# A change to a kernel

A Trainium2 kernel in Tile. Each change is traced through the code before it is run; then its result is given, and at the end why.

## The inputs

From the reference program:

~~~python
D_MODEL = 1024
BATCH = 1
SEQ = 256
DEPTH = 2
EPS = 1e-6
HEAD_DIM = 64
A_Q_HEADS = 8
A_KV_HEADS = 2
A_GROUP = A_Q_HEADS // A_KV_HEADS
WINDOW = 128
N_BUCKETS = 32
MAX_DISTANCE = 128
B_HEADS = 8
B_DK = 64
B_DV = 64
B_CONV = 4
CHUNK = 64
A_Q_W = A_Q_HEADS * HEAD_DIM
A_KV_W = A_KV_HEADS * HEAD_DIM
B_QK_W = B_HEADS * B_DK
B_V_W = B_HEADS * B_DV
B_QKV_W = 2 * B_QK_W + B_V_W
AB_SIZES = (A_Q_W, A_KV_W, A_KV_W, B_QKV_W, B_V_W, B_HEADS, B_HEADS)
AB_IN = sum(AB_SIZES)
AB_OUT = A_Q_W + B_V_W
LRU_WIDTH = D_MODEL
LRU_BLOCKS = 8
LRU_BW = LRU_WIDTH // LRU_BLOCKS
LRU_CONV = 4
LRU_C = 8.0
SC_WIDTH = D_MODEL // 2
SC_CONV = 3
CD_SIZES = (LRU_WIDTH, LRU_WIDTH, SC_WIDTH, SC_WIDTH, SC_WIDTH)
CD_IN = sum(CD_SIZES)
CD_OUT = LRU_WIDTH + SC_WIDTH
D_FF = 2816
N_EXPERTS = 8
TOP_K = 2
D_FF_EXPERT = 3584
N_EVEN = (DEPTH + 1) // 2
N_ODD = DEPTH // 2
kernel_name = 'hybrid_swa_deltanet_rglru_shortconv_moe'
~~~

The reference program's inputs, by name, type and shape:

~~~text
x: float32 [1, 256, 1024]
c: float32 [1, 1024]
rel_bias: float32 [32, 8]
ada_w: float32 [2, 1024, 6144]
ada_b: float32 [2, 6144]
norm_mix_w: float32 [2, 1024]
norm_ffn_w: float32 [2, 1024]
final_norm_w: float32 [1024]
ab_w_in: float32 [1, 1024, 2832]
attn_sinks: float32 [1, 8]
dn_conv_w: float32 [1, 4, 1536]
dn_a_log: float32 [1, 8]
dn_dt_bias: float32 [1, 8]
dn_norm_w: float32 [1, 64]
ab_w_out: float32 [1, 1024, 1024]
ffn_w_gate: float32 [1, 1024, 2816]
ffn_w_up: float32 [1, 1024, 2816]
ffn_w_down: float32 [1, 2816, 1024]
cd_w_in: float32 [1, 1024, 3584]
lru_conv_w: float32 [1, 4, 1024]
lru_conv_b: float32 [1, 1024]
lru_gate_a_w: float32 [1, 8, 128, 128]
lru_gate_a_b: float32 [1, 1024]
lru_gate_x_w: float32 [1, 8, 128, 128]
lru_gate_x_b: float32 [1, 1024]
lru_lambda: float32 [1, 1024]
sconv_w: float32 [1, 3, 512]
cd_w_out: float32 [1, 1536, 1024]
moe_router_w: float32 [1, 1024, 8]
moe_router_b: float32 [1, 8]
moe_w_gate: float32 [1, 8, 1024, 3584]
moe_w_up: float32 [1, 8, 1024, 3584]
moe_w_down: float32 [1, 8, 3584, 1024]
~~~

## The kernel

This version passes the check below. Parts that the changes do not touch are left out, as marked.

~~~python
import itertools
from contextlib import ExitStack
import numpy as np
import concourse.bass as bass
import concourse.tile as tile
from concourse import mybir
F32 = mybir.dt.float32
F32R = mybir.dt.float32r
BF16 = mybir.dt.bfloat16
I32 = mybir.dt.int32
AF = mybir.ActivationFunctionType
ALU = mybir.AluOpType
AX = mybir.AxisListType
PSUM = bass.MemoryType.PSUM
P = 128
T = 256
D = 1024
# ... lines 18 to 20 left out
NE = 8
NCH = FFE // 512
ORDER = 'qqqvqvvvkkaagaagttgttttttg'
PUMP = [8, 1, 3, 3, 4, 4, 0]
NF = 4
HALF = 64
# ... lines 27 to 35 stand in the diff
for _k, _n in COLS.items():
    COFF[_k] = (_o, _o + _n)
    _o += _n
NCOL = _o
CONSTS = dict(ident=128, stri=128, slot=128, rev8=8, ones=128,
# ... lines 41 to 47 left out
def shape_constants():
# ... lines 49 to 53 left out
    def put(name, a):
        out[:, KOFF[name][0]:KOFF[name][1]] = a
    put('ident', p == f)
    put('bones', p // 64 == f // 64)
    put('tri64', (p // 64 == f // 64) & (p <= f))
    put('stri', p < f)
    put('id64', s == c64)
    put('mneg', np.where(s <= c64, 0.0, -1e30))
    put('m8d', (s // 8 == c64 // 8) & (s < c64))
    put('mb8', (s // 16 == c64 // 16) & (s // 8 < c64 // 8))
# ... lines 64 to 70 stand in the diff
    return out
def t5_bucket(dist):
    import math
    d = np.maximum(dist, 0)
    large = 16 + (np.log(np.maximum(d, 1) / 16) / math.log(128 / 16) * 16).astype(np.int32)
    return np.where(d < 16, d, np.minimum(large, 31)).astype(np.int32)
def layout(i):
    f = {k: np.asarray(v) for k, v in i.items()}
    A = {}
    A['x'] = f['x'].reshape(2, P, D).transpose(1, 0, 2)
# ... lines 81 to 127 left out
class K:
# ... lines 129 to 136 left out
    def kc(self, name):
        a, b = KOFF[name]
        return self.konst[:, a:b] if b <= NKEEP else self.konst0[:, a - NKEEP:b - NKEEP]
    def late(self):
        nc, A = self.nc, self.A
# ... lines 142 to 152 stand in the diff
        a, b = src.shape[1:]
        for i in range(n):
            z = slice(a * b // n * i, a * b // n * (i + 1))
            self.nc.sync.dma_start(t[:, z], src.rearrange("p a b -> p (a b)")[:, z])
        return t[:, :a * b].rearrange("p (a b) -> p a b", a=a)
    def split(self, src):
        a, b = src.shape[1:]
# ... lines 160 to 163 left out
        hv = hi[:, :a * b].rearrange("p (a b) -> p a b", a=a)
        lv = lo[:, :a * b].rearrange("p (a b) -> p a b", a=a)
        self.nc.scalar.copy(hv, src)
# ... lines 167 to 172 left out
    def halves(self, src, by):
# ... lines 174 to 181 left out
        mm(ps, lh, rh, start=first, stop=False)
        mm(ps, lh, rl, start=False, stop=False)
        mm(ps, ll, rh, start=False, stop=last)
    def ada_col(self, l, j, dst, plus1):
        nc = self.nc
        for u in range(4):
            raw = self.raw(self.A['adaw'][l * 24 + j * 4 + u])
            for h in range(2):
                q = 2 * u + h
                junk = self.ap.tile([P, D], BF16, name="ajunk", bufs=1)
                nc.vector.scalar_tensor_tensor(junk, raw[:, h], 1.0, self.crow, op0=ALU.mult, op1=ALU.mult,
                                               accum_out=dst[:, q:q + 1])
# ... lines 194 to 219 left out
            ps = self.psm.tile([P, 4, P], F32, name="ms")
            for q in range(4):
                nc.tensor.transpose(ps[:, q], v[:, h * 4 + q:h * 4 + q + 1].to_broadcast([P, P]), self.kc('ident'))
            nc.scalar.copy(dst[:, h * 512:h * 512 + 512], ps.rearrange("p q c -> p (q c)"))
    def table(self, f, after):
        self.nc.scalar.activation(self.dum, after, f, bias=self.one, scale=0.0)
    def rstd(self, pool, junk=None):
        nc = self.nc
        ss = pool.tile([P, 4], F32, name="ss")
        for t in range(2):
            for h in range(2):
                hs = slice(h * 512, h * 512 + 512)
                j = pool.tile([P, 512], F32, name="junk", tag="cv", bufs=2) if junk is None else junk
                nc.scalar.activation(j, self.x[:, t, hs], AF.Square, accum_out=ss[:, 2 * t + h:2 * t + h + 1])
        r = pool.tile([P, 2], F32, name="rstd")
        nc.vector.tensor_tensor(r, ss[:, 0:4:2], ss[:, 1:4:2], op=ALU.add)
        nc.scalar.activation(r, r, AF.Sqrt, bias=self.eps, scale=1.0 / D)
        nc.vector.reciprocal(r, r)
        return r
# ... lines 239 to 256 left out
                nc.tensor.transpose(ps[:, t * P:(t + 1) * P], xs[t][:, k * P:(k + 1) * P], self.kc('ident'))
# ... lines 258 to 267 left out
            ps = self.psp.tile([P, 2, T], F32, name="pj", bufs=3)
# ... lines 269 to 276 left out
        hs = slice(h * 512, h * 512 + 512)
# ... lines 278 to 287 left out
        nc.scalar.activation(e, a, AF.Exp, scale=-1.0)
# ... lines 289 to 299 left out
    def mixer_ab(self, xT, wk, g1, Ac2, shc2):
        nc, A = self.nc, self.A
        kc = self.kc
        ident, bones = kc('ident'), kc('bones')
# ... lines 304 to 310 left out
            cv = wk.tile([P, 4, T], F32, name="cv", tag=tag, bufs=2 if tag == "cv" else 1)
# ... lines 312 to 346 left out
            ps = self.psp.tile([P, 512], F32, name="pj", bufs=3)
# ... lines 348 to 367 left out
        for _ in gk:
# ... lines 369 to 377 left out
                ps = self.psp.tile([P, 2, 256], F32, name="pj", bufs=3)
# ... lines 379 to 390 left out
        oT = []
# ... lines 392 to 408 left out
                pm = pms[kv, t] = wk.tile([P, 4, nk], F32, name="pm", tag=f"pm{t}")
                for i2 in range(0, 4, 2):
                    lg = self.psp.tile([P, 2, nk], F32, name="pj", bufs=3)
# ... lines 412 to 434 left out
                pT = wk.tile([P, 2, 4, P], F32, name="pT", bufs=1)
                for s in range(t + 1):
                    pp = self.psp.tile([P, 4, P], F32, name="pj", bufs=3)
# ... lines 438 to 440 left out
                po = self.psp.tile([P, 4, P], F32, name="pj", bufs=3)
# ... lines 442 to 533 left out
        for hh, ps in enumerate(pair(kn, kn)):
# ... lines 535 to 624 left out
        def turn(src, dsts):
            for t in range(2):
                kt = cb()
                for hp in range(4):
                    nc.tensor.transpose(kt.rearrange("p (q e) d -> p q (e d)", e=2)[:, hp],
                                        src[:, hp, t * P:(t + 1) * P], ident)
                for dst, v in dsts:
                    nc.vector.tensor_tensor(dst[:, t].rearrange("p q (e d) -> p (q e) d", e=2), kt,
                                            v[:, t * 8:t * 8 + 8, None].to_broadcast(H3), op=ALU.mult)
# ... lines 634 to 642 left out
        for hh, ps in enumerate(pair(kn, qn)):
# ... lines 644 to 686 left out
        Sd, last = None, None
# ... lines 688 to 711 left out
                S = wk.tile([P, 4, 64], F32, name="S", tag="S", bufs=4)
# ... lines 713 to 729 left out
        nc.vector.tensor_scalar(self.sp4, self.softplus_small(wk, nl, [P, 8], "sl"), 4.0, None, op0=ALU.mult)
        oThi, oTlo = oT
        for t in range(2):
# ... lines 733 to 735 left out
            ss = wk.tile([P, 8], F32, name="oss", bufs=2)
# ... lines 737 to 743 left out
            for b in range(4):
                nc.tensor.transpose(ps[:, b], of[:, b * P:(b + 1) * P], ident)
            ts_ = slice(t * P, (t + 1) * P)
            nc.scalar.copy(oThi[:, 4:8, ts_], ps)
            nc.vector.tensor_tensor(oTlo[:, 4:8, ts_], ps, oThi[:, 4:8, ts_].bitcast(F32), op=ALU.subtract)
        self.ada_row(0, 2, g1)
        self.fine = False
        accs = [self.psp.tile([P, 512], F32, name="pj", bufs=3) for _ in range(3)]
        accs.append(self.psm.tile([P, 512], F32, name="ms"))
        steps = self.out_proj('abo', 4, oT, g1, wk, accs)
        for i in range(4):
            if i == 2:
                self.fine = False
            if i == 2:
                self.ada_col(0, 4, Ac2, self.col('nf', 0, 8))
# ... lines 759 to 765 stand in the diff
            self.mm3(accs[t * 2 + h], (oT[0][:, k, ts_], oT[1][:, k, ts_]), (hv[:, 0, hs], lv[:, 0, hs]),
                     k == 0, k == nblk * 2 - 1)
        for b in range(nblk - 1):
            for kk, (hv, lv) in self.halves(self.A[name][b], 'k'):
                for t in range(2):
                    for h in range(2):
                        part(b * 2 + kk, t, h, hv, lv)
            yield
        ws = list(self.halves(self.A[name][nblk - 1], 'k'))
        for t in range(2):
            for h in range(2):
# ... lines 777 to 782 stand in the diff
        with tc.tile_pool(name="psd", bufs=1, space=PSUM, reuse_waits="tile") as psd, \
                tc.tile_pool(name="psg", bufs=3, space=PSUM, reuse_waits="tile") as psg:
            accs = [psd.tile([P, 512], F32, name=f"dn{i}") for i in range(4)]
            pend = None
            def down(hT, src, s):
                dn = self.split(src)
                for t in range(2):
                    ts_ = slice(t * P, (t + 1) * P)
                    for h in range(2):
                        hs = slice(h * 512, h * 512 + 512)
                        self.mm3(accs[t * 2 + h], (hT[0][:, ts_], hT[1][:, ts_]), (dn[0][:, 0, hs], dn[1][:, 0, hs]),
                                 s == 0, s == 21)
            for c in range(11):
                gu = [self.raw(A['fgu'][c, g]) for g in range(2)]
                rd = self.raw(A['fdn'][c])
                for s in range(2):
                    ps = psg.tile([P, 2, T], F32, name="gu")
                    cs = slice(s * P, (s + 1) * P)
                    for gi in range(2):
                        hv, lv = self.split(gu[gi][:, :, cs])
                        for k in range(8):
                            self.mm3(ps[:, gi], (hv[:, k], lv[:, k]), (xT[0][:, k], xT[1][:, k]), k == 0, k == 7)
                    hs_ = wk.tile([P, T], F32, name="hs", bufs=2)
# ... lines 806 to 809 left out
                    hl = wk.tile([P, T], F32R, name="hlo", bufs=2)
# ... lines 811 to 822 left out
    def mixer_cd(self, xT, oT, wk):
# ... lines 824 to 826 left out
        tt = wk.tile([P, 8, T], F32, name="lt", tag="lt")
        ii = wk.tile([P, 8, T], F32, name="li", tag="li")
        W2 = [P, 2, T]
        def run(b0, n, sink):
            for _ in self.proj_chan([A['cdw'][b0 + v] for v in range(n)], xT, sink):
                if b0 >= 8:
                    pump()
# ... lines 834 to 894 left out
        def put(k0, full):
            nc.scalar.copy(oh[:, k0:k0 + 2], full)
            nc.vector.tensor_tensor(ol[:, k0:k0 + 2], full, oh[:, k0:k0 + 2].bitcast(F32), op=ALU.subtract)
# ... lines 898 to 914 left out
        def yc_sink(u, ps):
# ... lines 916 to 918 left out
            put(2 * u, gy)
        for _ in between:
            pass
        run(4, 4, yc_sink)
        self.table(AF.Sqrt, oh[:, 7, 0:1].bitcast(F32))
        return oh, ol
    def route_weights(self, pool):
        nc = self.nc
        self.rw = pool.tile([P, 8, 8], F32, name="rw")
        nc.scalar.dma_start(self.rw, self.A['rw'])
        self.arw = pool.tile([P, 8, 8], F32, name="arw")
        nc.vector.tensor_tensor(self.arw, self.rw, self.A2c[:, :, None].to_broadcast([P, 8, 8]), op=ALU.mult)
        ps = self.psm.tile([P, 512], F32, name="ms")
        for k in range(8):
# ... lines 933 to 972 stand in the diff
        cand = lg
        for i in range(2):
            nc.vector.tensor_reduce(m[:, i], cand, axis=AX.X, op=ALU.max)
            sc = wk.tile(S, F32, name="score")
            nc.vector.tensor_tensor(sc, cand, m[:, i, :, None].to_broadcast(S), op=ALU.is_equal)
            nc.vector.tensor_tensor(sc, sc, rev, op=ALU.mult)
            ix = wk.tile([P, 2], F32, name="ix")
            nc.vector.tensor_reduce(ix, sc, axis=AX.X, op=ALU.max)
            nc.vector.tensor_tensor(sel[:, i], rev, ix[:, :, None].to_broadcast(S), op=ALU.is_equal)
# ... lines 982 to 989 stand in the diff
        nc.tensor.matmul(ps[:, 16:32], kc('ones'), mf, start=True, stop=True)
        nc.tensor.matmul(ps[:, 0:16], kc('stri'), mf, start=True, stop=True)
        tot = wk.tile(S, F32, name="tot")
        nc.vector.tensor_copy(tot, ps[:, 16:32].rearrange("p (t e) -> p t e", t=2))
        cnt = wk.tile([P, 8], F32, name="cnt")
        nc.vector.tensor_tensor(cnt, tot[:, 0], tot[:, 1], op=ALU.add)
        Q = [P, 8, 8]
        r8 = kc('rev8')
# ... lines 998 to 1000 left out
        nc.vector.tensor_tensor(ge, key[:, :, None].to_broadcast(Q), key[:, None, :].to_broadcast(Q), op=ALU.is_ge)
        nge = wk.tile([P, 8], F32, name="nge")
        nc.vector.tensor_reduce(nge, ge, axis=AX.X, op=ALU.add)
        perm = wk.tile(Q, F32, name="perm")
        nc.vector.tensor_tensor(perm, nge[:, None, :].to_broadcast(Q), r8[:, :, None].to_broadcast(Q), op=ALU.is_equal)
        pe = wk.tile(Q, F32, name="pe")
        nc.vector.tensor_tensor(pe, perm, r8[:, None, :].to_broadcast(Q), op=ALU.mult)
        ie = wk.tile([P, 8], F32, name="ie")
# ... lines 1009 to 1018 stand in the diff
            nc.vector.tensor_tensor(w, src[:, :, None, :].to_broadcast(R), perm[:, None].to_broadcast(R), op=ALU.mult)
# ... lines 1020 to 1029 stand in the diff
        self.table(AF.Silu, e[:, 0:1])
        w = wk.tile([P, 2], F32, name="w1")
        nc.vector.tensor_scalar(w, e, 1.0, None, op0=ALU.add)
        nc.vector.reciprocal(w, w)
        nc.vector.tensor_tensor(e, e, w, op=ALU.mult)
        gate = wk.tile(S, F32, name="gate")
        nc.vector.tensor_tensor(gate, sel[:, 0], w[:, :, None].to_broadcast(S), op=ALU.mult)
        nc.vector.tensor_tensor(sel[:, 1], sel[:, 1], e[:, :, None].to_broadcast(S), op=ALU.mult)
        nc.vector.tensor_tensor(gate, gate, sel[:, 1], op=ALU.add)
        self.gate = placed(gate, 2, "gatep")
        cntf = placed(cnt[:, None, :], 1, "cntp")[:, 0]
# ... lines 1041 to 1043 left out
        nc.vector.tensor_copy(ex[:, 0:NF], cntf[:, 0:NF])
        nc.vector.tensor_scalar(ex[:, NF:], cntf[:, NF:], float(P - HALF), None, op0=ALU.add)
        nc.vector.tensor_reduce(over[:, 8:9], ex, axis=AX.X, op=ALU.max)
        cnti = self.mp.tile([P, 9], I32, name="cnti")
        nc.vector.tensor_copy(cnti, over)
        self.cnti = cnti
        self.g2h = self.mp.tile([P, 512], F32, name="g2h")
# ... lines 1051 to 1121 stand in the diff
        nc.scalar.copy(pT, ps[:, 0:T])
        gs = wk.tile([P, 1], F32, name="gs" + half, bufs=2)
        nc.vector.tensor_copy(gs, ps[:, 256:257])
        X[e] += [pT, gs]
    def moe(self, wk, psg, psd):
# ... lines 1127 to 1136 stand in the diff
        X = {}
# ... lines 1138 to 1143 stand in the diff
            return CAP[chunks[i][0]] == HALF
        def unit(name, i, a):
            u = len(units)
            units.append((name, i, a))
# ... lines 1148 to 1151 left out
        def load(u):
            while len(pend) <= u:
                name, i, a = units[len(pend)]
                e, c = chunks[i]
                src = A[name][bass.ds(self.expert[e], 1), c, a].rearrange("e p k f -> p (e k) f")
                pend.append(self.raw(src, n=2 if len(units) - len(pend) <= 2 else 1))
# ... lines 1158 to 1167 left out
        def proj(name, i):
            e = chunks[i][0]
            for a in range(2):
                for s, j in enumerate(unit(name, i, a)):
                    def step(j=j, a=a, s=s):
                        if a + s == 0:
                            gu[name, i] = psg.tile([P, 512], F32, name="gu")
                        if half(i):
                            w, xf = part(j), X[e][0]
                            for k in range(2):
                                kk = a * 4 + s * 2 + k
# ... lines 1179 to 1182 left out
                        hv, lv = parts.pop(j)
                        xh, xl = X[e][:2]
# ... lines 1185 to 1221 left out
        def turn(i):
            h = st[i]
            ps = self.psp.tile([P, 4, P], F32, name="ms")
            for q in range(2 if half(i) else 4):
                nc.tensor.transpose(ps[:, q], h[:, q * P:(q + 1) * P], ident)
            yield
            if half(i):
                st[i] = wk.tile([P, 2, P], F32, name="hq", bufs=1)
                nc.scalar.copy(st[i], ps[:, 0:2])
                return
            hh = wk.tile([P, 4, P], F32R, name="hh", bufs=1)
            nc.scalar.copy(hh, ps)
            yield
            hl = wk.tile([P, 4, P], F32R, name="hl", bufs=1)
            nc.vector.tensor_tensor(hl, ps, hh.bitcast(F32), op=ALU.subtract)
            st[i] = (hh, hl)
        def scatter(e):
# ... lines 1239 to 1243 left out
            if CAP[e] == HALF:
# ... lines 1245 to 1252 left out
                for t in range(2):
                    for h in range(2):
                        z = slice(h * HALF, h * HALF + HALF)
                        ps = self.psp.tile([P, 512], F32, name="ms")
# ... lines 1257 to 1259 left out
                        xt = self.x[:, t, h * 512:h * 512 + 512]
# ... lines 1261 to 1265 left out
            for h in range(2):
# ... lines 1267 to 1271 left out
                nc.vector.tensor_tensor(yl, y, yh.bitcast(F32), op=ALU.subtract)
                yield
                if h == 0:
                    y = scale(acc[e][1], self.g2[:, 512:])
                    yield
                for t in range(2):
                    ps = self.psp.tile([P, 512], F32, name="ms")
                    nc.tensor.matmul(ps, pT[:, t * P:(t + 1) * P], yh, start=True, stop=False)
                    nc.tensor.matmul(ps, pT[:, t * P:(t + 1) * P], yl, start=False, stop=True)
                    yield
                    nc.vector.tensor_tensor(self.x[:, t, z], self.x[:, t, z], ps, op=ALU.add)
                    yield
        def spread(gen, ts):
# ... lines 1285 to 1291 stand in the diff
            if i:
                t = len(steps) - 1
                spread(turn(i - 1), (t, t + 1, t + 1) if i < n else (t - 2, t - 2, t - 2))
            if i < n:
# ... lines 1296 to 1300 left out
            if i:
                e, c = chunks[i - 1]
                down(i - 1)
                t = len(steps) - 1
                if c == NCH - 1 and i < n:
                    spread(scatter(e), [t + d for d in (SCATTER2 if CAP[e] == HALF else
# ... lines 1307 to 1315 stand in the diff
        for p, j in enumerate(order):
            t = use[j] - LEAD
            if p >= ring:
                t = max(t, use[order[p - ring]])
            make.setdefault(t, []).append(j)
        def refill(t):
            for j in make.get(t, ()):
                parts[j] = self.split(part(j))
        def run(t0, t1):
            for t in range(t0, t1):
                steps[t]()
# ... lines 1327 to 1373 stand in the diff
        top = nc.values_load(self.cnti[0:1, 8:9], min_val=0, max_val=T + P)
        with tc.If(top > P):
# ... lines 1376 to 1383 stand in the diff
                    nc.vector.tensor_copy(gs, ps[:, 256:257])
# ... lines 1385 to 1392 stand in the diff
                    with tc.For_i(0, NCH, 1) as c:
                        hg = []
                        for name in ('mg', 'mu'):
                            p = psg.tile([P, 512], F32, name="gu")
                            for a in range(2):
                                w = self.raw(A[name][bass.ds(self.expert[e], 1), bass.ds(c, 1), a].rearrange("e c p k f -> p (e c k) f"), self.rawp2)
                                for k in range(4):
                                    nc.tensor.matmul(p, xe[:, a * 4 + k], w[:, k], start=a + k == 0, stop=a * 4 + k == 7)
                            hg.append(p)
# ... lines 1402 to 1405 left out
                        p = self.psp.tile([P, 4, P], F32, name="ms")
                        for q in range(4):
                            nc.tensor.transpose(p[:, q], h[:, q * P:(q + 1) * P], ident)
                        hT = wk.tile([P, 4, P], F32, name="ohT", tag="yh", bufs=1)
                        nc.vector.tensor_copy(hT, p)
                        dn = [psg.tile([P, 512], F32, name="gu") for i in range(2)]
# ... lines 1412 to 1424 left out
                            p = self.psp.tile([P, 512], F32, name="ms")
                            nc.tensor.matmul(p, pT[:, t * P:(t + 1) * P], ya[:, hs], start=True, stop=True)
                            nc.vector.tensor_tensor(self.x[:, t, hs], self.x[:, t, hs], p, op=ALU.add)
    def go(self, stop=None):
        tc, nc, A = self.tc, self.nc, self.A
        es = ExitStack()
        with es:
            cp = es.enter_context(tc.tile_pool(name="cp", bufs=1))
# ... lines 1433 to 1436 left out
            self.rawp = es.enter_context(tc.tile_pool(name="rawp", bufs=5))
            self.hlp = es.enter_context(tc.tile_pool(name="hlp", bufs=4))
            self.gps = es.enter_context(ExitStack())
            self.gp = self.gps.enter_context(tc.tile_pool(name="growp", bufs=2))
# ... lines 1441 to 1457 left out
            self.eps = cp.tile([P, 1], F32, name="eps")
# ... lines 1459 to 1461 left out
    def body(self, es, cp, stop):
        tc, nc, A = self.tc, self.nc, self.A
        g1 = self.gp.tile([P, D], F32, name="grow")
        Ac = cp.tile([P, 8], F32, name="Ac", bufs=2)
        shc = cp.tile([P, 8], F32, name="shc", bufs=2)
        with tc.tile_pool(name="xtp", bufs=1, reuse_waits="tile") as self.xtp, tc.tile_pool(name="psm", bufs=1, space=PSUM) as self.psm:
            self.row(self.crow, self.cc)
            with tc.tile_pool(name="wk", bufs=1, reuse_waits="tile") as wk, \
                    tc.tile_pool(name="psp", bufs=3, space=PSUM, reuse_waits="tile") as self.psp:
                Ac2 = cp.tile([P, 8], F32, name="Ac", bufs=2)
                shc2 = cp.tile([P, 8], F32, name="shc", bufs=2)
                first = self.ada_first(Ac, shc)
# ... lines 1474 to 1484 left out
            cp2 = es.enter_context(tc.tile_pool(name="cp2", bufs=1, side="right", reuse_waits="tile"))
            self.n2, self.m2 = 4, 4
            with tc.tile_pool(name="rawpf", bufs=self.n2, side="right", reuse_waits="tile") as self.rawp2, \
                    tc.tile_pool(name="hlpf", bufs=self.m2, side="right", reuse_waits="tile") as self.hlp2, tc.tile_pool(name="wkf", bufs=1, reuse_waits="tile") as wk:
                g2 = self.gp.tile([P, D], F32, name="grow")
                g1b = self.gp.tile([P, D], F32, name="grow")
# ... lines 1491 to 1501 left out
                self.n2, self.m2 = 0, 0
# ... lines 1503 to 1506 left out
        self.n3 = 1
        self.rawp3 = es.enter_context(tc.tile_pool(name="rawp3", bufs=self.n3, side="right", reuse_waits="tile"))
        with tc.tile_pool(name="xtp", bufs=1, reuse_waits="tile") as self.xtp, tc.tile_pool(name="psm", bufs=1, space=PSUM) as self.psm, \
                tc.tile_pool(name="wk", bufs=1, reuse_waits="tile") as wk, \
                tc.tile_pool(name="psp", bufs=3, space=PSUM, reuse_waits="tile") as self.psp:
            oT = [self.xtp.tile([P, 12, T], F32R, name=n) for n in ("ohi", "olo")]
            xT = self.norm_T(wk, Ac, shc, ("lt", "li"))
# ... lines 1514 to 1520 stand in the diff
                return
        self.gps.close()
        with tc.tile_pool(name="mp", bufs=1, reuse_waits="tile") as self.mp, tc.tile_pool(name="psd0", bufs=1, space=PSUM, reuse_waits="tile") as psd0, \
                tc.tile_pool(name="psg2", bufs=3, space=PSUM, reuse_waits="tile") as psg, \
                tc.tile_pool(name="psd1", bufs=1, space=PSUM, reuse_waits="tile") as psd1, \
# ... lines 1526 to 1535 stand in the diff
    K(tc, A, out).go()
def kernel(**inputs):
    import concourse.bacc as bacc
# ... lines 1539 to 1541 left out
    for name, a in layout(inputs).items():
        arrays["in_" + name] = a
        A[name] = nc.dram_tensor("in_" + name, a.shape, mybir.dt.from_np(a.dtype), kind="ExternalInput").ap()
    out = nc.dram_tensor("out", (T, D), F32, kind="ExternalOutput").ap()
# ... lines 1546 to 1549 left out
~~~

## The check

Each version is built for the chip and then run in the instruction-level simulator with its race detector on. The run must end, and the outputs must be finite and agree with the reference within bounds. A version can fail by a data race, a semaphore race, a deadlock, NaN or inf, wrong values, a read of memory that it has not written, or a refusal by the build. The simulator fills memory that was never written with NaN and refuses most reads of bytes that still belong to an earlier tile. Tile gives a tile its slot at its first write; tiles of one tag take their slots in the order in which the code first writes them, while other ready work may be reordered; a deadlock over slots is found when the kernel is built.

## Change 1, to the kernel above

~~~diff
--- before.py
+++ after.py
@@ -27,9 +27,7 @@
 CAP = [P] * NF + [HALF] * (NE - NF)
 SCATTER = [0, 1, 2, 4, 6, 8, 10, 11, 12, 14, 16, 18, 20, 21]
 SCATTER_END = [0, 1, 2, 3, 4, 5, 6, 6, 7, 8, 9, 10, 11, 12]
-GATHER = [0, 6, 7, 8, 8, 9, 10, 11, 11, 12, 13]
 SCATTER2 = [0, 1, 2, 6, 7, 10, 11, 14, 15, 18, 19]
-GATHER2 = [0, 6, 7, 12, 13]
 LEAD = 6
 COLS = dict(c=8, ada=96, nm=16, nf=16, dnc=48, lcw=32, lcb=8, gab=8, gxb=8, lam=8, scw=12)
 COFF, _o = {}, 0
@@ -64,7 +62,7 @@
     put('mb16', (s // 32 == c64 // 32) & (s // 16 < c64 // 16))
     put('mexp', s // 8 == c64 // 8)
     put('id8', p % 8 == np.arange(8)[None, :])
-    put('slot', f + 0 * p)
+    put('slot', 1 + f + 0 * p)
     put('rev8', 8 - np.arange(8)[None, :] + 0 * p)
     put('ones', 1.0 + 0 * f + 0 * p)
     put('b8', p // 8 == f // 8)
@@ -142,11 +140,12 @@
         nc.sync.dma_start(self.konst0, A['konst'][:, NKEEP:])
         nc.sync.dma_start(self.rowp, A['rowp'].to_broadcast([P, 96]))
         nc.sync.dma_start(self.konst[:, P:], A['konst'][:, P:NKEEP])
+    def raw_tile(self):
+        self.nraw = (self.nraw + 1) % (self.n1 + self.n3 + self.n2)
+        pool = self.rawp if self.nraw < self.n1 else self.rawp3 if self.nraw < self.n1 + self.n3 else self.rawp2
+        return pool.tile([P, 2048], F32, name="raw")
     def raw(self, src, pool=None, n=1):
-        if pool is None:
-            self.nraw = (self.nraw + 1) % (self.n1 + self.n3 + self.n2)
-            pool = self.rawp if self.nraw < self.n1 else self.rawp3 if self.nraw < self.n1 + self.n3 else self.rawp2
-        t = pool.tile([P, 2048], F32, name="raw")
+        t = self.raw_tile() if pool is None else pool.tile([P, 2048], F32, name="raw")
         self.count += 1
         if self.count == 10:
             self.late()
@@ -759,7 +758,7 @@
             if i == 3:
                 self.ada_col(0, 3, shc2, None)
             next(steps)
-    def out_proj(self, name, nblk, oT, grow, wk, accs):
+    def out_proj(self, name, nblk, oT, grow, wk, accs, after=None):
         def part(k, t, h, hv, lv):
             ts_ = slice(t * P, (t + 1) * P)
             hs = slice(h * 512, h * 512 + 512)
@@ -777,6 +776,8 @@
                 for kk, (hv, lv) in ws:
                     part(nblk * 2 - 2 + kk, t, h, hv, lv)
                 self.residual(accs[t * 2 + h], t, h, grow, wk)
+                if after:
+                    after(t, h)
         yield
     def ffn(self, xT, g2, wk, fill):
         nc, A, tc = self.nc, self.A, self.tc
@@ -933,40 +934,59 @@
             nc.tensor.matmul(ps[:, 0:8], self.sh2c[:, k:k + 1].to_broadcast([P, P]), self.rw[:, k], start=k == 0, stop=k == 7)
         self.lb = pool.tile([P, 8], F32, name="lb")
         nc.vector.tensor_tensor(self.lb, ps[:, 0:8], self.rowp[:, 24:32], op=ALU.add)
-    def route(self, wk, psg, psd):
+    def logits(self, wk, pool):
+        nc = self.nc
+        hT = wk.tile([P, 2, 8, P], F32, name="hT", tag="lt")
+        pl = self.psm.tile([P, 512], F32, name="ms")
+        ss = wk.tile([P, 4], F32, name="ss")
+        todo = [(t, h) for t in range(2) for h in range(2)]
+        turned = []
+        def turn():
+            t, h = todo.pop(0)
+            xt = self.x[:, t, h * 512:h * 512 + 512]
+            ps = self.psp.tile([P, 4, P], F32, name="pj", bufs=3)
+            for kk in range(4):
+                nc.tensor.transpose(ps[:, kk], xt[:, kk * P:(kk + 1) * P], self.kc('ident'))
+            (nc.scalar.copy if todo else nc.vector.tensor_copy)(hT[:, t, 4 * h:4 * h + 4], ps)
+            j = wk.tile([P, 512], F32, name="junk", tag="cv", bufs=2)
+            nc.scalar.activation(j, xt, AF.Square, accum_out=ss[:, 2 * t + h:2 * t + h + 1])
+            turned.append((t, h))
+        def times():
+            t, h = turned.pop(0)
+            for k in range(4 * h, 4 * h + 4):
+                nc.tensor.matmul(pl[:, t * 8:t * 8 + 8], hT[:, t, k], self.arw[:, k], start=k == 0, stop=k == 7)
+        def after(t, h):
+            if t and not h:
+                turn()
+            if t and h:
+                for _ in range(3):
+                    turn()
+                    times()
+                times()
+        yield after
+        r = self.r2 = pool.tile([P, 2], F32, name="r2")
+        nc.vector.tensor_tensor(r, ss[:, 0:4:2], ss[:, 1:4:2], op=ALU.add)
+        nc.scalar.activation(r, r, AF.Sqrt, bias=self.eps, scale=1.0 / D)
+        nc.vector.reciprocal(r, r)
+        self.lg = pool.tile([P, 2, 8], F32, name="lg")
+        for t in range(2):
+            nc.vector.scalar_tensor_tensor(self.lg[:, t], pl[:, t * 8:t * 8 + 8], r[:, t:t + 1], self.lb,
+                                           op0=ALU.mult, op1=ALU.add)
+    def route(self, wk):
         nc, kc = self.nc, self.kc
         S = [P, 2, 8]
         self.fw = self.mp.tile([P, D], F32, name="fw")
         nc.scalar.dma_start(self.fw, self.A['fnw'].to_broadcast([P, D]))
-        rw, arw, lb = self.rw, self.arw, self.lb
         for name in ("h", "hh", "hl", "sg", "y", "yh", "yl"):
             wk.tile([P, 512], F32, name=name)
-        hT = [wk.tile([P, 8, P], F32, name="hT", tag="xeh", bufs=2) for _ in range(2)]
-        pl = psd[0].tile([P, 512], F32, name="dn0")
-        for t in range(2):
-            for h in range(2):
-                ps = self.psp.tile([P, 4, P], F32, name="ms")
-                for kk in range(4):
-                    nc.tensor.transpose(ps[:, kk], self.x[:, t, (4 * h + kk) * P:(4 * h + kk + 1) * P], kc('ident'))
-                hv = hT[t][:, 4 * h:4 * h + 4]
-                if t * 2 + h in (0, 1):
-                    nc.scalar.copy(hv, ps)
-                else:
-                    nc.vector.tensor_copy(hv, ps)
-                for kk in range(4):
-                    k = 4 * h + kk
-                    nc.tensor.matmul(pl[:, t * 8:t * 8 + 8], hT[t][:, k], arw[:, k],
-                                     start=k == 0, stop=k == 7)
-        r = self.rstd(self.mp, psd[1].tile([P, 512], F32, name="dn1"))
-        self.hn = self.mp.tile([P, 2, D], F32, name="hn")
+        lg, r = self.lg, self.r2
+        hn = [self.raw_tile().bitcast(F32R).rearrange("p (t d) -> p t d", t=2) for _ in range(2)]
+        self.hn = hn
         for t in range(2):
             for h in range(2):
                 hs = slice(h * 512, h * 512 + 512)
-                self.hn_last = nc.scalar.activation(self.hn[:, t, hs], self.x[:, t, hs], AF.Copy, scale=r[:, t:t + 1]).ins
+                nc.scalar.activation(hn[0][:, t, hs], self.x[:, t, hs], AF.Copy, scale=r[:, t:t + 1])
         self.table(AF.Exp, r[:, 0:1])
-        lg = wk.tile(S, F32, name="lg")
-        for t in range(2):
-            nc.vector.scalar_tensor_tensor(lg[:, t], pl[:, t * 8:t * 8 + 8], r[:, t:t + 1], lb, op0=ALU.mult, op1=ALU.add)
         rev = kc('rev8')[:, None, :].to_broadcast(S)
         m = wk.tile([P, 2, 2], F32, name="m12")
         sel = wk.tile([P, 2, 2, 8], F32, name="sel")
@@ -982,8 +1002,7 @@
             if i == 0:
                 cand = wk.tile(S, F32, name="cand")
                 nc.vector.scalar_tensor_tensor(cand, sel[:, 0], -3.0e38, lg, op0=ALU.mult, op1=ALU.add)
-        pm = wk.tile([P, 2, 2, 8], F32, name="posmask")
-        mask, pos = pm[:, 0], pm[:, 1]
+        mask = wk.tile(S, F32, name="mask")
         nc.vector.tensor_tensor(mask, sel[:, 0], sel[:, 1], op=ALU.add)
         ps = self.psp.tile([P, 512], F32, name="ms")
         mf = mask.rearrange("p t e -> p (t e)")
@@ -1009,10 +1028,13 @@
         nc.vector.tensor_reduce(ie, pe, axis=AX.X, op=ALU.add)
         iei = self.mp.tile([P, 8], I32, name="iei")
         nc.vector.tensor_scalar(iei, ie, -1.0, 8.0, op0=ALU.mult, op1=ALU.add)
-        self.expert = nc.values_load_multi_w_load_instructions(
-            iei[0:1, 0:8], engines=(mybir.EngineType.SP,), min_val=0, max_val=NE - 1)[1]
-        nc.vector.tensor_copy(pos, ps[:, 0:16].rearrange("p (t e) -> p t e", t=2))
-        nc.vector.tensor_tensor(pos[:, 1], pos[:, 1], tot[:, 0], op=ALU.add)
+        self.iei = iei
+        self.expert = {}
+        self.expert_load(NF, 1)
+        pos = wk.tile(S, F32, name="pos")
+        nc.vector.tensor_tensor(tot[:, 1], ps[:, 8:16], tot[:, 0], op=ALU.add)
+        nc.vector.scalar_tensor_tensor(pos[:, 0], ps[:, 0:8], 1.0, mask[:, 0], op0=ALU.add, op1=ALU.mult)
+        nc.vector.scalar_tensor_tensor(pos[:, 1], tot[:, 1], 1.0, mask[:, 1], op0=ALU.add, op1=ALU.mult)
         def placed(src, n, name):
             R = [P, n, 8, 8]
             w = wk.tile(R, F32, name="placew", tag=f"placew{n}")
@@ -1020,10 +1042,15 @@
             out = self.mp.tile([P, n, 8], F32, name=name)
             nc.vector.tensor_reduce(out, w, axis=AX.X, op=ALU.add)
             return out
-        pmp = placed(pm.rearrange("p a t e -> p (a t) e"), 4, "pmp")
-        self.mask, self.pos = pmp[:, 0:2], pmp[:, 2:4]
-        self.po0 = self.onehot(self.mp, NF, 0, "po0")
-        self.po0_last = self.oh_last
+        self.pos = placed(pos, 2, "posp")
+        po = self.po = self.mp.tile([P, 2, sum(CAP)], F32R, name="poall")
+        self.hsel(0, NF, HALF, NE - NF)
+        for t in range(2):
+            for h in range(2):
+                hs = slice(h * 512, h * 512 + 512)
+                nc.vector.scalar_tensor_tensor(hn[1][:, t, hs], self.x[:, t, hs], r[:, t:t + 1], hn[0][:, t, hs].bitcast(F32),
+                                               op0=ALU.mult, op1=ALU.subtract)
+        self.hsel((NE - NF) * HALF, 0, P, NF)
         e = wk.tile([P, 2], F32, name="e2")
         nc.vector.tensor_tensor(e, m[:, 1], m[:, 0], op=ALU.subtract)
         nc.scalar.activation(e, e, AF.Exp)
@@ -1051,71 +1078,85 @@
         for h in range(2):
             z = slice(h * HALF, h * HALF + HALF)
             nc.gpsimd.tensor_copy(self.g2h[z], self.g2[z, h * 512:h * 512 + 512])
-    def onehot(self, wk, e, base, name="po"):
-        nc = self.nc
-        po = wk.tile([P, 2, P], F32, name=name, bufs=2 if name == "po" else 1)
-        sl, to = self.kc('slot'), [po[:, t] for t in range(2)]
-        if CAP[e] == HALF and not base:
-            sl = sl[:, None, 0:HALF].to_broadcast([P, 2, HALF])
-            to = [x.rearrange("p (a b) -> p a b", a=2) for x in to]
-        pos = self.pos
-        if base:
-            pos = wk.tile([P, 2, 8], F32, name="posb")
-            nc.vector.tensor_scalar(pos, self.pos, -float(base), None, op0=ALU.add)
+    def expert_load(self, e, n):
+        v = self.nc.values_load_multi_w_load_instructions(
+            self.iei[0:1, e:e + n], engines=(mybir.EngineType.SP,), min_val=0, max_val=NE - 1)[1]
+        for i in range(n):
+            self.expert[e + i] = v[i]
+    def hsel(self, c, e, m, n):
+        R = [P, n, m]
         for t in range(2):
-            self.oh_last = nc.vector.tensor_scalar(to[t], sl, pos[:, t, e:e + 1], self.mask[:, t, e:e + 1],
-                                                   op0=ALU.is_equal, op1=ALU.mult).ins
-        return po
-    def slots(self, po, e):
+            self.nc.vector.tensor_tensor(self.po[:, t, c:c + n * m].rearrange("p (e s) -> p e s", e=n),
+                                         self.kc('slot')[:, None, 0:m].to_broadcast(R),
+                                         self.pos[:, t, e:e + n, None].to_broadcast(R), op=ALU.is_equal)
+    def po_of(self, e, t):
+        c = (e - NF) * HALF if CAP[e] == HALF else (NE - NF) * HALF + e * P
+        return self.po[:, t, c:c + CAP[e]].bitcast(F32)
+    def slots(self, po, e, m):
         nc = self.nc
         ps = self.psp.tile([P, 512], F32, name="ms")
+        for z in range(0, P, m):
+            o = ps[z:z + m]
+            for t in range(2):
+                if m == P:
+                    nc.tensor.transpose(o[:, t * P:(t + 1) * P], po(t), self.kc('ident'))
+                else:
+                    nc.tensor.matmul(o[:, t * P:(t + 1) * P], po(t), self.kc('ident'), start=True, stop=True)
+            for t in range(2):
+                nc.tensor.matmul(o[:, 256:257], po(t), self.gate[:, t, e:e + 1], start=t == 0, stop=t == 1)
+        return ps
+    def gather(self, po, p, k):
         for t in range(2):
-            nc.tensor.transpose(ps[:, t * P:(t + 1) * P], po[:, t], self.kc('ident'))
-        for t in range(2):
-            nc.tensor.matmul(ps[:, 256:257], po[:, t], self.gate[:, t, e:e + 1], start=t == 0, stop=t == 1)
-        return ps
-    def gather(self, po, ps, k0):
-        for k, p in enumerate(ps, k0):
-            for t in range(2):
-                self.nc.tensor.matmul(p, self.hn[:, t, k * P:(k + 1) * P], po[:, t, 0:p.shape[1]], start=t == 0, stop=t == 1)
+            for v in self.hn:
+                self.nc.tensor.matmul(p, v[:, t, k * P:(k + 1) * P], po(t), start=t == 0 and v is self.hn[0],
+                                      stop=t == 1 and v is self.hn[1])
     def modulate(self, eng, out, ps, k):
         a, b = self.A2c[:, k:k + 1], self.sh2c[:, k:k + 1]
         if eng is self.nc.scalar:
             eng.activation(out, ps, AF.Identity, scale=a, bias=b)
         else:
             eng.tensor_scalar(out, ps, a, b, op0=ALU.mult, op1=ALU.add)
-    def expert_in(self, wk, e, X, first=False):
+    def gather_half(self, X):
         nc = self.nc
-        po = self.po0 if first else self.onehot(wk, e, 0)
-        if CAP[e] == HALF:
-            xf = wk.tile([P, 8, HALF], F32, name="xeq", bufs=2)
-            X[e] = [xf]
+        m = (NE - NF) * HALF
+        xq = self.mp.tile([P, 8, m], F32, name="xq")
+        for k in range(0, 8, 2):
+            ps = self.psp.tile([P, 2, m], F32, name="ms")
+            for i in range(2):
+                self.gather(lambda t: self.po[:, t, 0:m], ps[:, i], k + i)
+                self.modulate((nc.scalar, nc.vector)[i], xq[:, k + i], ps[:, i], k + i)
+        for e in range(NF, NE):
+            X[e] = [xq[:, :, (e - NF) * HALF:(e - NF + 1) * HALF]]
+    def gather_full(self, wk, X, a, xf):
+        nc = self.nc
+        c = (NE - NF) * HALF + a * P
+        if xf is None:
+            for e in (a, a + 1):
+                X[e] = [wk.tile([P, 8, P], F32R, name=n, bufs=2) for n in ("xeh", "xel")]
+        for k in range(8):
+            ps = self.psp.tile([P, 2, P], F32, name="ms")
+            self.gather(lambda t: self.po[:, t, c:c + 2 * P], ps.rearrange("p a s -> p (a s)"), k)
+            if xf is not None:
+                self.modulate((nc.scalar, nc.vector)[k % 2], xf[:, k].rearrange("p a s -> p (a s)"), ps.rearrange("p a s -> p (a s)"), k)
+            else:
+                f = wk.tile([P, 2, P], F32, name="xf", tag="y")
+                for i in range(2):
+                    self.modulate(nc.scalar, X[a + i][0][:, k], ps[:, i], k)
+                self.modulate(nc.vector, f, ps, k)
+                for i in range(2):
+                    nc.vector.tensor_tensor(X[a + i][1][:, k], f[:, i], X[a + i][0][:, k].bitcast(F32), op=ALU.subtract)
             yield
-            ps = self.psp.tile([P, 8, HALF], F32, name="ms")
-            self.gather(po, [ps[:, k] for k in range(8)], 0)
+    def expert_split(self, wk, X, e, xf):
+        X[e] = [wk.tile([P, 8, P], F32R, name=n, bufs=2) for n in ("xeh", "xel")]
+        for k4 in range(2):
+            ks = slice(k4 * 4, k4 * 4 + 4)
+            self.nc.scalar.copy(X[e][0][:, ks], xf[:, ks])
             yield
-            for k in range(8):
-                self.modulate(nc.vector if first and k % 2 else nc.scalar, xf[:, k], ps[:, k], k)
+            self.nc.vector.tensor_tensor(X[e][1][:, ks], xf[:, ks], X[e][0][:, ks].bitcast(F32), op=ALU.subtract)
             yield
-        else:
-            xh = wk.tile([P, 8, P], F32R, name="xeh", bufs=2)
-            xl = wk.tile([P, 8, P], F32R, name="xel", bufs=2)
-            X[e] = [xh, xl]
-            yield
-            for k4 in range(2):
-                ks = slice(k4 * 4, k4 * 4 + 4)
-                ps = self.psp.tile([P, 4, P], F32, name="ms")
-                self.gather(po, [ps[:, k] for k in range(4)], k4 * 4)
-                yield
-                f = wk.tile([P, 4, P], F32, name="xf", tag="y")
-                for k in range(4):
-                    self.modulate(nc.scalar, f[:, k], ps[:, k], k4 * 4 + k)
-                yield
-                nc.scalar.copy(xh[:, ks], f)
-                yield
-                nc.vector.tensor_tensor(xl[:, ks], f, xh[:, ks].bitcast(F32), op=ALU.subtract)
-                yield
-        ps = self.slots(po, e)
+    def expert_slots(self, wk, X, e):
+        nc = self.nc
+        ps = self.slots(lambda t: self.po_of(e, t), e, CAP[e])
         yield
         half = "h" if CAP[e] == HALF else ""
         pT = wk.tile([P, T], F32R, name="poT" + half, bufs=2)
@@ -1127,10 +1168,10 @@
         nc, A = self.nc, self.A
         fs = [(e, c) for e in range(NF) for c in range(NCH)]
         hs = [(e, c) for e in range(NF, NE) for c in range(NCH)]
-        chunks = [hs[0], *fs[0:2]]
-        for a, b in zip(fs[2:], hs[1:]):
-            chunks += [a, b]
-        chunks.append(hs[-1])
+        chunks = [hs[0], *fs[0:4]]
+        for a, b in zip(fs[4:], hs[1:]):
+            chunks += [b, a]
+        chunks += hs[-3:]
         n = len(chunks)
         assert n == NE * NCH
         ident = self.kc('ident')
@@ -1138,6 +1179,7 @@
         units, parts, pend = [], {}, []
         steps, due = [], {}
         use, order = {}, []
+        xf23 = self.mp.tile([P, 8, 2, P], F32, name="xf23")
         gu, st, acc = {}, {}, {}
         ring = self.m1 + self.m2
         def half(i):
@@ -1285,7 +1327,6 @@
             for t in ts:
                 at(t, lambda: next(gen, None))
             at(ts[-1], lambda: [None for _ in gen])
-        gens = {e: self.expert_in(wk, e, X, first=e == NF) for e in range(NE)}
         for i in range(n + 1):
             if i < n:
                 proj('mg', i)
@@ -1307,9 +1348,11 @@
                                                         SCATTER_END if e == NF - 1 else SCATTER)])
             if i < n:
                 e, c = chunks[i]
-                if c == 3 and e + 1 not in (NF, NE):
+                if c == 3:
                     t = len(steps) - 1
-                    spread(gens[e + 1], [t + d for d in (GATHER2 if CAP[e] == HALF else GATHER)])
+                    spread(self.expert_slots(wk, X, e), [t, t + 1])
+                    if e + 1 in (2, 3):
+                        spread(self.expert_split(wk, X, e + 1, xf23[:, :, e - 1]), [t + 2, t + 4, t + 6, t + 8])
         last = len(steps) - 1
         assert max(due) <= last
         make = {}
@@ -1327,47 +1370,48 @@
                 for f in due.get(t, ()):
                     f()
                 refill(t)
+        load(3)
+        self.expert_load(0, NF)
+        self.expert_load(NF + 1, NE - NF - 1)
         with self.tc.manual_schedule():
-            for _ in gens[NF]:
-                pass
-            spread(gens[0], [0, 1, 1, 2, 2, 3, 3, 4, 4, 5, 6])
-            with self.tc.issue_after(self.hn_last), self.tc.issue_after(self.po0_last):
-                for t in range(min(make), 0):
-                    refill(t)
-            run(0, last - 3)
-            load(len(units) - 1)
+            self.gather_half(X)
         self.overflow(wk, psg)
+        spread(self.gather_full(wk, X, 0, None), range(8))
+        spread(self.gather_full(wk, X, 2, xf23), range(8, 16))
         with self.tc.manual_schedule():
-            run(last - 3, last + 1)
-        self.last_scatter(wk, psg, acc[NE - 1], *X[NE - 1][-2:])
-    def last_scatter(self, wk, psg, acc, pT, gs):
+            for t in range(min(make), 0):
+                refill(t)
+            run(0, last + 1)
+        self.last_scatter(wk, psg, psd, acc[NE - 1], *X[NE - 1][-2:])
+    def last_scatter(self, wk, psg, psd, acc, pT, gs):
         nc = self.nc
         ss = wk.tile([P, 4], F32, name="ss")
         r = wk.tile([P, 2], F32, name="rstd")
         junk = wk.tile([P, 512], F32, name="junk", tag="sg")
         halves = [slice(h * 512, h * 512 + 512) for h in range(2)]
         y = wk.tile([P, 512], F32, name="yz", tag="y")
+        pss = [psd[h].tile([P, 512], F32, name=f"dn{h}") for h in range(2)]
+        pss += [psg.tile([P, 512], F32, name="gu") for h in range(2)]
+        for t in range(2):
+            for h in range(2):
+                nc.tensor.matmul(pss[2 * t + h], self.kc('ident'), self.x[:, t, halves[h]], start=True, stop=False)
         nc.vector.scalar_tensor_tensor(y, acc, gs, self.g2h, op0=ALU.mult, op1=ALU.mult)
         self.table(AF.Sqrt, y[:, 0:1])
+        for t in range(2):
+            for h in range(2):
+                z = slice(h * HALF, h * HALF + HALF)
+                nc.tensor.matmul(pss[2 * t + h], pT[z, t * P:(t + 1) * P].bitcast(F32), y[z], start=False, stop=True)
         for t in range(2):
             o = wk.tile([P, D], F32, name="ofin", tag="xeh", bufs=2)
             rt = r[:, t:t + 1]
             for h in range(2):
-                hs = halves[h]
-                ps = psg.tile([P, 512], F32, name="gu")
-                z = slice(h * HALF, h * HALF + HALF)
-                nc.tensor.matmul(ps, pT[z, t * P:(t + 1) * P].bitcast(F32), y[z], start=True, stop=True)
-                xt = self.x[:, t, hs]
-                nc.vector.tensor_tensor(xt, xt, ps, op=ALU.add)
-                nc.scalar.activation(junk, xt, AF.Square, accum_out=ss[:, 2 * t + h:2 * t + h + 1])
-                nc.gpsimd.tensor_tensor(o[:, hs], xt, self.fw[:, hs], op=ALU.mult)
+                nc.scalar.activation(junk, pss[2 * t + h], AF.Square, accum_out=ss[:, 2 * t + h:2 * t + h + 1])
             nc.vector.tensor_tensor(rt, ss[:, 2 * t:2 * t + 1], ss[:, 2 * t + 1:2 * t + 2], op=ALU.add)
             nc.scalar.activation(rt, rt, AF.Sqrt, bias=self.eps, scale=1.0 / D)
             nc.vector.reciprocal(rt, rt)
-            nc.vector.tensor_scalar(o[:, 0:512], o[:, 0:512], rt, None, op0=ALU.mult)
-            nc.scalar.activation(o[:, 512:], o[:, 512:], AF.Copy, scale=rt)
-            for hs in halves:
-                nc.sync.dma_start(self.out[t * P:(t + 1) * P, hs], o[:, hs])
+            for h, hs in enumerate(halves):
+                nc.vector.scalar_tensor_tensor(o[:, hs], pss[2 * t + h], rt, self.fw[:, hs], op0=ALU.mult, op1=ALU.mult)
+                (nc.scalar if t and h else nc.sync).dma_start(self.out[t * P:(t + 1) * P, hs], o[:, hs])
     def overflow(self, wk, psg):
         nc, A, tc = self.nc, self.A, self.tc
         ident = self.kc('ident')
@@ -1376,8 +1420,12 @@
             for e in range(NE):
                 cnt = nc.values_load(self.cnti[0:1, e:e + 1], min_val=0, max_val=T)
                 with tc.If(cnt > CAP[e]):
-                    po = self.onehot(wk, e, CAP[e])
-                    ps = self.slots(po, e)
+                    pos = wk.tile([P, 2], F32, name="posb")
+                    nc.vector.tensor_scalar(pos, self.pos[:, :, e], -float(CAP[e]), None, op0=ALU.add)
+                    pv = wk.tile([P, 2, P], F32R, name="opo", tag="hl", bufs=1)
+                    for t in range(2):
+                        nc.vector.tensor_tensor(pv[:, t], self.kc('slot'), pos[:, t:t + 1].to_broadcast([P, P]), op=ALU.is_equal)
+                    ps = self.slots(lambda t: pv[:, t].bitcast(F32), e, P)
                     pT = wk.tile([P, T], F32, name="opT", tag="yl", bufs=1)
                     nc.scalar.copy(pT, ps[:, 0:T])
                     gs = wk.tile([P, 1], F32, name="ogs")
@@ -1385,8 +1433,8 @@
                     xe = wk.tile([P, 8, P], F32, name="oxe", tag="xeh", bufs=2)
                     for k4 in range(2):
                         ps = self.psp.tile([P, 4, P], F32, name="ms")
-                        self.gather(po, [ps[:, k] for k in range(4)], k4 * 4)
                         for k in range(4):
+                            self.gather(lambda t: pv[:, t], ps[:, k], k4 * 4 + k)
                             self.modulate(nc.vector, xe[:, k4 * 4 + k], ps[:, k], k4 * 4 + k)
                     ya = wk.tile([P, D], F32, name="oya", tag="xel", bufs=2)
                     nc.vector.memset(ya, 0.0)
@@ -1514,7 +1562,10 @@
             self.mixer_cd(xT, oT, wk)
             self.route_weights(cp2)
             accs = [self.psp.tile([P, 512], F32, name="cb", bufs=4) for _ in range(4)]
-            for _ in self.out_proj('cdo', 6, oT, g1b, self.xtp, accs):
+            logits = self.logits(wk, cp2)
+            for _ in self.out_proj('cdo', 6, oT, g1b, self.xtp, accs, next(logits)):
+                pass
+            for _ in logits:
                 pass
             self.dump('x3', self.x)
             if stop == 'cd':
@@ -1526,10 +1577,11 @@
                 tc.tile_pool(name="psdh", bufs=1, space=PSUM, reuse_waits="tile") as psdh, \
                 tc.tile_pool(name="psp2", bufs=2, space=PSUM, reuse_waits="tile") as self.psp:
             psd = (psd0, psd1, psdh)
-            self.n2 = 8
+            self.n2 = 7
+            self.nraw = -1
             with tc.tile_pool(name="wkm", bufs=1, reuse_waits="tile") as wk:
                 with tc.tile_pool(name="rawp2", bufs=self.n2, reuse_waits="tile") as self.rawp2:
-                    self.route(wk, psg, psd)
+                    self.route(wk)
                     self.moe(wk, psg, psd)
                     self.dump('x4', self.x)
 def build(tc, A, out):
~~~

### Trace

1. The diff, in order.
   - The `GATHER` tables go. The `slot` constant becomes 1..128.
   - `raw_tile` is split out of `raw`. `out_proj` gets an `after` hook.
   - `logits` now runs in the cd phase: `hT` under tag `lt`, `pl` in the `psm` bank, `r2` and `lg` in `cp2`.
   - `route` puts `hn` hi/lo in two raw tiles, loads expert registers piecewise, keeps `pos` as (position+1)·mask, and holds all one-hots in `poall`.
   - `slots`, `gather`, `gather_half`, `gather_full`, `expert_split` and `expert_slots` replace `expert_in`.
   - The chunk order changes, and `overflow` moves ahead of the steps.
   - `last_scatter` accumulates x in PSUM (`dn0`, `dn1`, two `gu`).
   - `n2` becomes 7 and `nraw` becomes -1.

2. Do the shifted slots still select correctly? `pos[:, 0]` is (ps+1)·mask, so an unrouted token has 0 and a routed one has 1 or more. `slot` starts at 1, so 0 never matches, and the mask factor can go. In overflow `pos - CAP[e]` gives 1 for the first overflowing token and -CAP for unrouted ones. `tot[:, 1]` is overwritten only after `cnt` read it, and Tile tracks that write-after-read. The DVE operations take at most one PSUM tensor input each. Selection closes.

3. Does `logits` get its x blocks in time? The trips of `after`: (0,0) and (0,1) do nothing. (1,0) turns block (0,0). (1,1) turns (0,1), (1,0), (1,1), with three `times`, then a fourth. That is four turns and four `times`, each `times` popping an already turned block. Block (1,1) is turned after its own residual, since the hook follows `self.residual`. In `pl` the t=0 group finishes k=7 before t=1 issues its start, so the bit clear over the whole bank (the Trainium skill's PSUM page) hurts no open group. `arw` and `lb` are written by `route_weights` before `next(logits)`. Banks: `cb` 4, `pj` 3, `ms` 1, total 8. `hT` is 2·8·128 = 2048 floats, the size of `lt`'s 8·256.

4. Does the one-hot layout agree between writer and reader? `hsel(0, NF, 64, 4)` writes columns 0..255, and `hsel(256, 0, 128, 4)` writes 256..767, which is sum(CAP) = 768. `po_of(5)` starts at 64; `po_of(0)` at 256; `po_of(3)` at 640. `gather_full(a=2)` uses c = 256+256 = 512 with width 256, covering experts 2 and 3. Outputs are F32R tiles, and `hn` is written through F32R views, so both matmul operands share the dtype.

5. PSUM groups in `slots`: for m=64, z=0 writes partitions 0..63 and z=64 writes 64..127, separate quadrants. Column 256 has its t=0 start immediately followed by t=1. All 128 rows of columns 0..256 are written before `pT` and `gs` read them. `gather_half` puts two [P,256] groups in one bank, the first complete before the second starts; the reads by ScalarE and VectorE on that bank are serialized by Tile's tracker.

6. Does `hn` survive in the raw ring? The ring is 5+1+7 = 13. With `nraw = -1`, `hn` takes indices 0 and 1 in `rawp`. Units 0..3 take 2, 3, 4 and 5 (the last in `rawp3`). Unit 10 takes 12, and unit 11 returns to index 0, in `rawp` like `hn[0]`. `hn[0]` is held until the last gather, due at step 15. A load traced before that and left with only `hn`'s slots could be a slot deadlock. Chunk 0 is steps 0..7 (units 0..3), chunk 1 steps 8..15 (units 4..7), then the down of chunk 0, units 8 and 9. At two steps per unit these take 16..19, unit 10 takes 20 and 21, and unit 11 starts at 22. Its split is at 22-6 = 16, after step 15's due work. The bodies of `down` and `part` are left out; with these counts the order holds, by one step. Fewer steps in a half down would undercut it, but no printed line shows that.

7. Do the first chunks get their inputs? Chunk 0 is (4,0), filled by `gather_half`. `gather_full(0)` runs k=0..7 at steps 0..7, and chunk 1 reads `X[0]` from step 8. `xf23` is complete after step 15, long before `expert_split` for 2 and 3. `X[2]` takes the `xeh` slot of `X[0]`, allocated at expert 1's c=3, by which time expert 0's projections are traced. Chunk count is 1+4+48+3 = 56 = n. With the first full use at 8, `min(make)` is 2 and the pre-run refill range is empty, which is harmless.

8. Expert registers: chunk 0's units 0..3 all belong to expert 4, loaded by `expert_load(NF, 1)`. The other seven are loaded before overflow and before any step. `iei` is in `mp` and remains.

9. Overflow moved earlier: it adds into `self.x`, while later gathers read `hn`, already computed. Scatter adds commute with it. `pv` under `hl` is 256 floats in a 512-float slot. Its raws use `rawp2`, from which units 0..3 took nothing. PSUM tags `gu` and `ms` are free of step tiles.

10. `last_scatter`: `dn0`, `dn1` and two `gu` are four distinct banks, while expert 7's accumulator lies in `psdh`. Expert 3's last chunk is index 52, with its scatter reads before these tiles. Each bank gets one start (identity times x) and one accumulating matmul. h=1 uses rows 64..127 in its own bank, so the two row tiles never share one. `x` is not updated, but only the `dump` call follows. `o` is written whole before its DMA.

11. Space: added `xf23` 8 KiB, `xq` 8, `poall` 6; removed `hn` 8, one raw slot 8, `xeq` 4, `po` and `po0` 3. The listed changes shrink by 1 KiB.

12. No fault follows from the printed lines. The riskiest access would be unit 11 reusing `hn[0]`'s slot, if it were given that one; the order of `range(8, 16)` against the split at step 16 covers that case, with the step count of `down` unseen. The forecast is that it passes, with deadlock as the main residual risk.

Verdict before the run: it passes the check (chance of passing: 74 in 100).

### Result

The version passed the check. It also gave the right result on a Trainium2 chip.

## Why change 1 passed

A near version deadlocked:

~~~text
DeadlockException: Deadlock detected!
Tile raw_6356 (needed by I-6268, BassTileConditionalBlock from kernel.py::1420) is waiting for a slot of tag 'raw' (without tag= or offset=, a tile's tag is its name) of pool 'rawp2' (bufs=7); only 6 of that tag's slots are held (by raw_6129, raw_6131, raw_6133, raw_6135, raw_6202, raw_6204), but this control-flow block can't start until as many are free as its body uses.
If the tiles on a line above must be live at the same time, raise bufs= for their tag or give some of them another tag.
  line 1598, in kernel: with tile.TileContext(nc) as tc:
~~~

From that version to this one:

~~~diff
--- before.py
+++ after.py
@@ -1374,5 +1374,4 @@
         self.expert_load(0, NF)
         self.expert_load(NF + 1, NE - NF - 1)
-        load(5)
         with self.tc.manual_schedule():
             self.gather_half(X)
@@ -1580,4 +1579,5 @@
             psd = (psd0, psd1, psdh)
             self.n2 = 7
+            self.nraw = -1
             with tc.tile_pool(name="wkm", bufs=1, reuse_waits="tile") as wk:
                 with tc.tile_pool(name="rawp2", bufs=self.n2, reuse_waits="tile") as self.rawp2:
~~~

The easiest place to break was `overflow`, which now comes before the expert steps while weights are already prefetched. Its body draws raw tiles from `self.rawp2`, four in the `mg`/`mu` loop alone. The near version's message gives the rule: a control-flow block cannot start until as many slots of the tag are free as its body uses. It found 6 of the 7 `raw` slots of `rawp2` held, so one was free.

In this version `self.nraw = -1` restarts the rotation. The two `hn` tiles take indices 0 and 1, and `load(3)` takes 2, 3, 4 and 5. With `bufs=5` in `rawp` and one slot in `rawp3`, none of these six is in `rawp2`, so all 7 slots are free for the block.

The near version lacked the reset and also called `load(5)`, which prefetches units 4 and 5. Likely the held `raw_6202` and `raw_6204` are those two, and the four earlier names units 0 to 3; the message does not say. Prefetched weights are used only by steps traced after the block, which the slot order of the tags `gu` and `ms` and `manual_schedule` keep behind it, so they could not be released first. By the count, `load(5)` with the reset would hold only indices 6 and 7 in `rawp2`; neither that version nor `load(3)` without the reset is shown, so the run does not separate the two edits.

The trace in hindsight. The forecast was right. Step 9 held the deciding fact in one clause, "from which units 0..3 took nothing", supported by step 6's indices 2, 3, 4 and 5. It did not state that the block needs its slots free before it starts, and step 12 named unit 11 on `hn[0]`'s slot as the riskiest access instead. Step 10's clause that `o` is written whole before its DMA is loose: each half of `o` is written before that half's own DMA, and the first DMA is issued before the second half is written. The recount agrees: ring 13, 56 chunks, index 52 for expert 3's last chunk, 768 one-hot columns, the space of step 11's listed changes down 1 KiB. Steps 6, 7 and 10 rested partly on left-out lines (`down`, `part`, the building of `order`, expert 7's accumulator). The pass settles unit 11's load for the build, and the chip gave right results.

To carry over. When a conditional block moves ahead of code whose buffers are prefetched, count which slots of the block's own pool and tag those prefetched tiles hold, starting from the rotation counter's actual value, against what the block's body uses.
